# A change to a kernel

A Trainium2 kernel in raw Bass. Each change is traced through the code before it is run; then its result is given, and at the end why.

## The inputs

From the reference program:

~~~python
D_MODEL = 1024
BATCH = 1
SEQ = 512
DEPTH = 1
DEC_BATCH = 8
DEC_SEQ = 8
PAST_LEN = 2048
PAGE_SIZE = 128
CONV_DIM = 512
CONV_WIDTH = 31
N_HEADS = 8
QK_NOPE = 64
QK_ROPE = 32
QK_HEAD = QK_NOPE + QK_ROPE
V_HEAD = 64
Q_LORA = 384
KV_LORA = 256
ROPE_BASE = 10000.0
SCALE = QK_HEAD ** -0.5
Q_BLOCK = 128
D_FF = 2816
EPS = 1e-6
IN_SPLITS = (2 * CONV_DIM,
             2 * CONV_DIM + Q_LORA,
             2 * CONV_DIM + Q_LORA + KV_LORA,
             2 * CONV_DIM + Q_LORA + KV_LORA + QK_ROPE,
             2 * CONV_DIM + Q_LORA + KV_LORA + QK_ROPE + D_MODEL)
IN_COLS = 2 * CONV_DIM + Q_LORA + KV_LORA + QK_ROPE + 2 * D_MODEL
kernel_name = 'macaron_conv_mla_gated_hybrid_step'
~~~

The reference program's inputs, by name, type and shape:

~~~text
x_prompt: float32 [1, 512, 1024]
x_sample: float32 [8, 8, 1024]
cache_ckv: float32 [1, 160, 128, 256]
cache_kpe: float32 [1, 160, 128, 32]
state_conv: float32 [1, 8, 30, 512]
page_table: int32 [8, 16]
norm_ffn1: float32 [1, 1024]
ffn1_w_gu: float32 [1, 1024, 5632]
ffn1_w_down: float32 [1, 2816, 1024]
norm_mix: float32 [1, 1024]
w_in: float32 [1, 1024, 3744]
conv_w: float32 [1, 31, 512]
conv_b: float32 [1, 512]
conv_ln_g: float32 [1, 512]
conv_ln_b: float32 [1, 512]
w_conv_out: float32 [1, 512, 1024]
q_a_norm: float32 [1, 384]
w_uq: float32 [1, 384, 768]
kv_a_norm: float32 [1, 256]
w_uk: float32 [1, 256, 8, 64]
w_uv: float32 [1, 256, 8, 64]
q_head_norm: float32 [1, 96]
k_head_norm: float32 [1, 96]
w_attn_out: float32 [1, 512, 1024]
w_out: float32 [1, 1024, 1024]
norm_ffn2: float32 [1, 1024]
ffn2_w_gu: float32 [1, 1024, 5632]
ffn2_w_down: float32 [1, 2816, 1024]
~~~

## The kernel

This version passes the check below. Parts that the changes do not touch are left out, as marked.

~~~python
from contextlib import ExitStack
import numpy as np
import concourse.bass as bass
from concourse import mybir
F32 = mybir.dt.float32
F32R = mybir.dt.float32r
I32 = mybir.dt.int32
ALU = mybir.AluOpType
ACT = mybir.ActivationFunctionType
AX = mybir.AxisListType.X
ds = bass.ds
P = 128
D = 1024
KD = D // P
TP, NS, DS_ = 512, 8, 8
TS = NS * DS_
T = TP + TS
HALF = T // 2
PT_TILES = TP // P
# ... lines 20 to 27 left out
CT = C // P
W = 31
PRE = W - 1
H, DN, DR, DV = 8, 64, 32, 64
DH = DN + DR
QL, KL = 384, 256
LAT = QL + KL + DR
LATC = -(-LAT // P)
PAST, PAGE = 2048, 128
NP = PAST // PAGE
SCALE = float(DH) ** -0.5
# ... lines 39 to 42 left out
EXT = EXT_S + NS * SEG
HQ = H * DS_
# ... lines 45 to 48 left out
RAWS, HIS = 4, 2
# ... lines 50 to 73 left out
def layer(nc, x_t, cols_in, pages_t, pages_in, pages_k, state_conv, page_table, w, const, out):
    ctx = ExitStack()
    with ctx:
# ... lines 77 to 86 left out
        def sem(name):
            return ctx.enter_context(nc.semaphore(name))
# ... lines 89 to 173 left out
        s_buf = place("s_buf", [P, 2, NP + 1, HQ], F32, S2 + 4 * CT * EXT)
        cT_hi = place("cT_hi", [P, 2, 2 * KL], F32R, S2 + 22656)
        cT_lo = place("cT_lo", [P, 2, 2 * KL], F32R, S2 + 26752)
# ... lines 177 to 181 left out
        c_nat = place("c_nat", [P, 2, NP, KL + DR], F32, A0)
        assert 8 * NP * (KL + DR) <= S1 - A0
# ... lines 184 to 187 left out
        RING = 8
        c_ring = place("c_ring", [P, RING, KL], F32, S3)
        kpeT = place("kpeT", [P, 2, P], F32, rstd_at)
# ... lines 191 to 198 left out
        p_two = place("p_two", [P, NP + 1, 2, HQ], F32R, ring_at)
        PAGE_COLS = KL + 2
        HI_SLOT = 2080
        c_hi = [place(f"c_hi{j}", [P, 2, PAGE_COLS], F32R, at) for j, at in enumerate((
            ring_at + 4 * (NP + 1) * 2 * HQ, hi_at, hi_at + HI_SLOT, tb_at + 4 * NS * NP))]
        c_lo = place("c_lo", [P, 2, NP, KL + DR], F32R, A0)
# ... lines 205 to 228 left out
        def up_block(f, u):
            return early_rows if isinstance(u, int) and u == 0 else up_rows
# ... lines 231 to 237 left out
        def x_part(t):
            return next(i for i, (a, b) in enumerate(X_PARTS) if a <= t < b)
# ... lines 240 to 254 left out
        gate_in, up_in = [sem(f"gate_in{b}") for b in range(2)], sem("up_in")
        w7_sum, w7_hi, w7_lo, up2_lo, w7_used = (sem(n) for n in ("w7_sum", "w7_hi", "w7_lo", "up2_lo", "w7_used"))
        part_read, c_done, gate_act, plain_lo_done = (sem(n) for n in ("part_read", "c_done", "gate_act", "plain_lo_done"))
# ... lines 258 to 264 stand in the diff
        pool_step = sem("pool_step")
        ss_done, lat_inv, lat_root, lat_norm, kpe_done = (sem(n) for n in ("ss_done", "lat_inv", "lat_root", "lat_norm", "kpe_done"))
        q_roped, head_sq, head_red, q_gained, k_full, head_inv, head_root = (sem(n) for n in (
# ... lines 268 to 270 left out
        half_used, y_gated = sem("half_used"), sem("y_gated")
        masked, maxed, den_done = sem("masked"), sem("maxed"), sem("den_done")
# ... lines 273 to 280 stand in the diff
            return c_ring[:, at:at + 2, :].rearrange("p t c -> p (t c)")
        ct_hi, ct_lo = sem("ct_hi"), sem("ct_lo")
        page_mm, page_sq, page_red = (sem(n) for n in ("page_mm", "page_sq", "page_red"))
        pe_scored, scores_copied, scores_read = (sem(n) for n in ("pe_scored", "scores_copied", "scores_read"))
        q_hi_done, q_split = sem("q_hi_done"), sem("q_split")
        kpe_sq, kpe_red, kinv_done, kroot_done, new_copied, max_done, max_tr, diag_done, max_mm, shifted, p_done, p_summed, pages_used, lat_mm, lat_scaled, lat_tr, lat_read = (
            sem(n) for n in ("kpe_sq", "kpe_red", "kinv_done", "kroot_done", "new_copied", "max_done", "max_tr", "diag_done",
                             "max_mm", "shifted", "p_done", "p_summed", "pages_used", "lat_mm", "lat_scaled", "lat_tr", "lat_read"))
# ... lines 289 to 302 left out
        def stage(eng, h):
            for m, (dst, src) in enumerate(((q_head, q_nat), (k_head, k_nat))):
                inv = head_ss[:, m, 0:PT_TILES, ds(h, 1)].broadcast_to([P, PT_TILES, DH])
                ins = eng.tensor_tensor(dst[:, :, :], src[:, 0:PT_TILES, ds(h, 1), :].rearrange("p i h d -> p i (h d)"), inv, ALU.mult)
            ins.then_inc(staged, 1)
# ... lines 308 to 342 left out
        def of(u, m, c):
            return m * u + c if isinstance(u, int) else u[0] * (2 * m) + (m * u[1] + c)
        def set_uses(f, u, b, more):
            return 32 * (f * ((SEVEN[0] + 1 - b) // 2) + more) + (16 * (u - b) if isinstance(u, int) else u[0] * 32 + 16 * (u[1] - b))\
                if isinstance(u, int) else u[0] * 32 + (16 * (u[1] - b) + 32 * (f * ((SEVEN[0] + 1 - b) // 2) + more))
# ... lines 348 to 357 left out
        def load_chunk(sp, n, r, src, k0, k1, col, width, wait=True):
# ... lines 359 to 362 left out
            for a, b in ((k0, mid), (mid, k1)):
                sp.dma_start(dst[:, a - k0:b - k0, :], src[:, a:b, ds(col, width)]).then_inc(w_in_sem[r], 16)
        def arrived(n, r):
            return 32 * (n // RAWS + 1) if isinstance(n, int) else (n - r) * (32 // RAWS) + 32
# ... lines 367 to 371 left out
        def split_lo(pool, n, r, size):
            pool.wait_ge(w_hi_done, n + 1)
            for c in range(4):
                part = slice(c * size // 4, (c + 1) * size // 4)
                ins = pool.tensor_tensor(w_lobuf[:, r, part], w_rawbuf[:, r, part],
                                         w_hibuf[:, r % HIS, part].bitcast(F32), ALU.subtract)
            ins.then_inc(w_lo_done, 1)
        def half_product(pe, r, s, h, kts, hi, lo):
            for i, k in enumerate(kts):
# ... lines 381 to 383 left out
                for j, (a, b) in enumerate(((wh, hi), (wh, lo), (wl, hi))):
# ... lines 385 to 387 left out
        def product(pe, r, s, kts, hi, lo, width=P, w0=0, first=True, last=True, wait_k=None):
            for i, k in enumerate(kts):
# ... lines 390 to 394 left out
                for j, (a, b) in enumerate(((wh, hi), (wh, lo), (wl, hi))):
# ... lines 396 to 401 left out
        assert LAT - KEY_TILE * P == DR
        def key_parts(n):
            return w_hibuf[:, n % HIS, 0:2 * KD * DR].rearrange("p (k j c) -> p k j c", j=2, c=DR)
        def key_raw(n):
            return w_rawbuf[:, n % RAWS, 0:KD * DR].rearrange("p (k c) -> p k c", c=DR)
        def sequences(eng, seq):
            seq(0, 0, 1, False, True)
            with eng.Fori(0, NS // 2 - 2) as i:
# ... lines 410 to 412 left out
            seq(NS - 2, 0, NS // 2, True, True)
            seq(NS - 1, 1, NS // 2, True, False)
# ... lines 415 to 421 stand in the diff
            return not isinstance(s, int) or s <= STACKED
# ... lines 423 to 429 stand in the diff
            if stacked(r + 1):
# ... lines 431 to 436 stand in the diff
            return (s, t) if isinstance(s, int) else (None, t)
        def kpe_page(s, g):
# ... lines 439 to 450 left out
        def k_cols(b):
            return slice(SQ, KQ) if b == 0 else slice(0, KN)
        def s_cols(b):
            return slice(0, SQ) if b == 0 else slice(KN, KQ)
        def q_cols_of(b):
            return slice(0, SQ) if b == 0 else slice(SQ + KN, KQ + SQ)
        def queries(s):
            return q_lat[:, :, ds(s, 1), :, :].rearrange("p k s h q -> p k (s h q)")
        @block.sync
        def _(sp):
# ... lines 461 to 487 left out
            def load_seven(f, wv, u, b):
                col = of(u, P, PLAIN[f] * P)
                first = isinstance(u, int)
                for slot, k0 in ((GATE1, 0), (GATE2, KH)):
# ... lines 492 to 494 left out
                    sp.dma_start(dst, wv[:, k0:k0 + KH, ds(col, P)]).then_inc(gate_in[b], 16)
                if not first or u or f:
                    sp.wait_ge(up2_lo, unit_sums(f, u, 1, 0))
                for half, k0 in enumerate((0, KH)):
                    dst = up_block(f, u)[:, half, :].rearrange("p (k c) -> p k c", c=P)
                    sp.dma_start(dst, wv[:, k0:k0 + KH, ds(of(u, P, PLAIN[f] * P + DFF), P)]).then_inc(up_in, 16)
# ... lines 501 to 559 left out
            sp.dma_start(out["kpe_s"][0].rearrange("s t c -> (s t) c"), lat[0:TS, PT_TILES, QL + KL:LAT]).then_inc(stored, 16)
            sp.wait_ge(rows_done, 2 * NT)
            sp.dma_start(pages[:, :], page_table.rearrange("(a s) p -> a (s p)", a=1)).then_inc(state_in, 16)
# ... lines 563 to 613 stand in the diff
            sp.wait_ge(ct_lo, NS * PAIRS)
            sp.dma_start(w_uv[:, :, :], w["w_uv"][0].rearrange("(k p) h d -> p k (h d)", p=P)).then_inc(late_in, 16)
            sp.wait_ge(page_mm, NS * NP)
            sp.wait_ge(pe_scored, NS * (NP // 4))
# ... lines 618 to 636 left out
            for h in range(2):
                half = slice(h * HALF, (h + 1) * HALF)
                sp.wait_ge(x_done, 4 * KD + h)
                sp.dma_start(yv[:, KD - 1, half], xT[:, KD - 1, half]).then_inc(stored, 16)
            sp.wait_ge(stored, 16 * (CT + 5) + 16 * (KD + 1))
        @block.gpsimd
        def _(pool):
# ... lines 644 to 647 left out
            for n in range(2):
                pool.wait_ge(w_hi_done, n + 1)
                for c in range(4):
                    part = slice(c * KD * P // 4, (c + 1) * KD * P // 4)
                    pool.tensor_tensor(w_lobuf[:, n, part], w_rawbuf[:, n, part], w_hibuf[:, n, part].bitcast(F32), ALU.subtract)\
# ... lines 653 to 670 left out
            pool.tensor_tensor(key_parts(n)[:, :, 1, :], key_raw(n), key_parts(n)[:, :, 0, :].bitcast(F32), ALU.subtract).then_inc(w_lo_done, 1)
            pool.wait_ge(w_lo_done, n_gate)
            pool.tensor_tensor(add_parts[:, :], ident[0:2 * DR, 0:DR], ident[0:2 * DR, DR:2 * DR], ALU.add)
# ... lines 674 to 676 left out
            for c in range(4):
                part = slice(c * KD * P // 4, (c + 1) * KD * P // 4)
                ins = pool.tensor_tensor(w_lobuf[:, n_gate % RAWS, part], w_rawbuf[:, n_gate % RAWS, part],
                                         w_hibuf[:, n_gate % HIS, part].bitcast(F32), ALU.subtract).then_inc(w_piece, 1)
# ... lines 681 to 689 left out
            def link(ins):
                steps[0] += 1
                ins.then_inc(pool_step, 1)
# ... lines 693 to 700 left out
            pool.sem_inc(pages_used, EARLY_PAIRS)
            for i in range(NT):
# ... lines 703 to 705 left out
                pool.tensor_copy(k_nat[0:n, i, :, DN:DH], lat[0:n, i, None, QL + KL:LAT].broadcast_to([n, H, DR])).then_inc(k_full, 1)
# ... lines 707 to 730 left out
            pool.memset(s_buf[TS:P, :, NP, :], MASKED).then_inc(filled, 1)
            pool.wait_ge(filled, 5)
            for part in (p_two[TS:P, NP, :, :], new_hi[TS:P, :], new_lo[TS:P, :]):
# ... lines 734 to 741 left out
            pool.tensor_tensor(new_lo[0:TS, :], c_new[:, :], new_hi[0:TS, 0:KL].bitcast(F32), ALU.subtract).then_inc(filled, 1)
            pool.wait_ge(filled, 17)
            def split_pair(r, b, j):
                two = slice(2 * j, 2 * j + 2)
                pool.wait_ge(p_done, high_made(r, j))
# ... lines 747 to 771 stand in the diff
            for t in range(1, KD):
                n = n_merge + t
                split_lo(pool, n, n % RAWS, KD * P)
# ... lines 775 to 780 left out
        def _(act):
# ... lines 782 to 788 left out
            def x_parts(v, t, c, gain, x_hi=x_hi):
                act.wait_ge(x_done, t + (KD * v + 1))
                act.wait_ge(acc_done, t + (KD * v - 1))
                tile = xT[:, ds(t, 1), :]
                act.activation(sq[:, c % 2:c % 2 + 1, :], tile, ACT.Square).then_inc(sq_done, 1)
                act.activation(x_hi[:, ds(t, 1), :], tile, ACT.Copy, scale=cols[:, ds(t + gain, 1)]).then_inc(xh_done, 1)
# ... lines 795 to 805 left out
            def weight_hi(f, u, b, slot):
                if isinstance(u, int) and u == 1:
                    act.wait_ge(w_used, (n_ffn1_up, n_ffn2_up)[f] + 2 * PLAIN[f])
                elif not (isinstance(u, int) and u == 0):
# ... lines 810 to 820 left out
            def first_part(f, u):
                act.wait_ge(w7_used, unit_sums(f, u, 7, 1))
                if f or not (isinstance(u, int) and u == 0):
# ... lines 824 to 828 left out
            def seven(f, u, b, nxt):
                for slot in HI_ORDER[:2]:
                    weight_hi(f, nxt, 1 - b, slot)
                first_part(f, u)
                for slot in HI_ORDER[2:]:
                    weight_hi(f, nxt, 1 - b, slot)
# ... lines 835 to 943 left out
            def gate(g, q0=q_gate):
                act.wait_ge(unit_read, g + (q0 + 1))
                act.activation(gates[:, ds(g, 1), :], gates[:, ds(g, 1), :], ACT.Sigmoid).then_inc(sigmoid_done, 1)
# ... lines 947 to 955 left out
            def link(ins):
                steps[0] += 1
                ins.then_inc(act_step, 1)
# ... lines 959 to 974 left out
            for i in range(NT):
                n = P if i < PT_TILES else TS
                for m, src in enumerate((q_nat, k_nat)):
# ... lines 978 to 994 left out
            def pT_copy(h, g):
                b0, b1, bank = GROUPS[g]
                act.wait_ge(prob_tr, h * 3 + (g + 1))
                if g == 0 and not (isinstance(h, int) and h == 0):
# ... lines 999 to 1001 left out
            def exps(h, half):
                act.wait_ge(bias_done, h * 2 + (half + 1))
                for qi in (2 * half, 2 * half + 1):
                    act.activation(prob[:, qi, 0:(qi + 1) * P], score_tile(qi), ACT.Exp,
                                   bias=small[:, 1, qi:qi + 1], scale=SCALE, accum_out=small[:, 2, qi:qi + 1]).then_inc(exp_done, 1)
            def q_copy(h):
                act.wait_ge(head_tr, h + 1)
                if not (isinstance(h, int) and h == 0):
# ... lines 1010 to 1035 left out
            act.activation(w_ukT[:, :, :].rearrange("p h c -> p (h c)"), ps[0:DN, 2:6, :].rearrange("p b n -> p (b n)"), ACT.Copy).then_inc(ukT_done, 1)
            act.wait_ge(pv_done, H)
            act.activation(kq_hi[:, :, :, SQ:KQ], w_uk[:, :, :].rearrange("p k (g c) -> p k g c", g=2), ACT.Copy).then_inc(q_hi_done, 1)
# ... lines 1039 to 1045 stand in the diff
            act.wait_ge(prep_mm, 1)
            pages_hi(0, 0)
            act.activation(q_lat[:, 1].rearrange("p s h q -> p h s q"), ps[:, 4, :].rearrange("p (h s q) -> p h s q", h=H, s=NS), ACT.Copy).then_inc(prep_lat, 1)
            act.wait_ge(prep_lat, 2)
            queries_hi(0, 0)
            def soft_act(r, b):
                act.wait_ge(kinv_done, r + 1)
                act.activation(k_inv[:, :, :], k_inv[:, :, :], ACT.Sqrt).then_inc(kroot_done, 1)
                act.activation(s_buf[0:TS, b, NP, :], s_new[:, ds(r, 1), :, :].rearrange("p s h q -> p (s h q)"), ACT.Copy).then_inc(new_copied, 1)
                yield
                act.wait_ge(shifted, r + 1)
                for half in range(2):
                    t = slice(half * NP // 2, (half + 1) * NP // 2)
                    last = half == 1
                    if stacked(r + 1):
                        act.activation(p_two[:, t, 0, :], s_buf[:, b, t, :], ACT.Exp, scale=SCALE)
                        if last:
                            act.activation(p_two[0:TS, NP, 0, :], s_buf[0:TS, b, NP, :], ACT.Exp, scale=SCALE)
                    ins = act.activation(s_buf[:, b, t, :], s_buf[:, b, t, :], ACT.Exp, scale=SCALE)
                    if last:
                        ins = act.activation(s_buf[0:TS, b, NP, :], s_buf[0:TS, b, NP, :], ACT.Exp, scale=SCALE)
# ... lines 1067 to 1073 stand in the diff
                soft = soft_act(s - 1, 1 - b) if prev else None
                for pp in range(NP // 2):
                    if pp + 1 < NP // 2 or nxt:
                        pages_hi(s, pp + 1)
                    if pp == 4 and nxt:
                        queries_hi(s + 1, 1 - b)
                    for u in range(2):
# ... lines 1081 to 1083 left out
                        act.activation(s_buf[:, b, t, :].rearrange("p (g c) -> p g c", g=2), ps[:, n:n + 2, s_cols(b)], ACT.Copy).then_inc(scores_copied, 1)
# ... lines 1085 to 1087 left out
                        if not (isinstance(s, int) and s == 0 and t < 2):
                            act.wait_ge(page_red, s * NP + (t - 1))
                        act.activation(sq[:, u, 0:H * DN].rearrange("p (g c) -> p g c", g=2), ps[:, n:n + 2, k_cols(b)], ACT.Square).then_inc(page_sq, 1)
                        if prev and t in (1, 8, 9):
                            next(soft)
                        if prev and stacked(s):
                            if 2 <= t < 2 + EARLY_PAIRS:
                                pair_high(s - 1, 1 - b, t - 2, uses + (b - 1))
                            if t - LATE_AT in (0, 1):
                                for j in range(2):
                                    pair_high(s - 1, 1 - b, EARLY_PAIRS + 2 * (t - LATE_AT) + j, uses + (b - 1))
# ... lines 1099 to 1109 left out
                    if not nxt:
# ... lines 1111 to 1159 left out
        def _(pe):
# ... lines 1161 to 1371 left out
            def prob_transposes(h, g):
# ... lines 1373 to 1376 left out
                elif not (isinstance(h, int) and h == 0):
# ... lines 1378 to 1382 left out
            def values(h, bank=PV_BANK):
                if not (isinstance(h, int) and h == 0):
                    pe.wait_ge(o_done, h)
                for g, (b0, b1, _) in enumerate(GROUPS):
                    pe.wait_ge(probT_done, h * 3 + (g + 1))
                    for b in range(b0, b1):
                        i, k = blocks[b]
                        mm = pe.matmul(ps[:, bank, i * DV:(i + 1) * DV], probT[:, b, :], v_nat[:, k, ds(h * DV, DV)], start=k == 0, stop=k == i)
# ... lines 1391 to 1431 left out
            pe.transpose(ps[0:DR, 6, 0:TS], k_nat[0:TS, PT_TILES, 0, DN:DH], ident[0:TS, 0:TS]).then_inc(prep_tr, 1)
# ... lines 1433 to 1438 left out
            def new_scores():
# ... lines 1440 to 1443 left out
                pe.matmul(ps[0:TS, 7, :], kpeT_new[:, :], q_pe[0:DR, :, 0, :], start=False, stop=True)\
                    .then_inc(prep_mm, 1)
            def soft_pe(r, b):
# ... lines 1447 to 1449 left out
                yield
                pe.wait_ge(diag_done, r + 1)
# ... lines 1452 to 1457 stand in the diff
                            t = 2 * j + u
                            two = p_two[:, t].rearrange("p h n -> p (h n)")
                            pe.matmul(ps[:, 7, 0:PAGE_COLS], two, c_hi[j % EARLY_PAIRS][:, u, :], start=t == 0, stop=False)
                            mm = pe.matmul(ps[:, 7, 0:KL], two, page_lo(b, t), start=False, stop=False)
                        mm.then_inc(pages_used, 1)
                        if j < PAIRS - 1:
                            yield
                    two = p_two[:, NP].rearrange("p h n -> p (h n)")
                    pe.matmul(ps[:, 7, 0:KL], two, new_lo[:, :], start=False, stop=False)
                    pe.matmul(ps[:, 7, 0:PAGE_COLS], two, new_hi[:, :], start=False, stop=True).then_inc(lat_mm, 1)
# ... lines 1468 to 1478 left out
                pe.wait_ge(p_done, exp_made(r, 1))
                for t in range(NP):
                    mm = pe.matmul(ps[0:HQ, 7, 0:KL], s_buf[:, b, t, :], c_nat[:, b, t, 0:KL], start=t == 0, stop=False)
                    if t % 2:
                        mm.then_inc(pages_used, 1)
                pe.matmul(ps[0:HQ, 7, 0:KL], s_buf[0:TS, b, NP, :], c_new[:, :], start=False, stop=False)
                pe.wait_ge(p_summed, r + 1)
                pe.matmul(ps[0:HQ, 7, KL:KL + 1], den_sum[:, :], ones[:, 0:1], start=False, stop=False)
                pe.matmul(ps[0:HQ, 7, KL:KL + 1], s_buf[0:TS, b, NP, :], ones[0:TS, 0:1], start=False, stop=True).then_inc(lat_mm, 1)
# ... lines 1488 to 1494 left out
            def kpe_scores(s, g):
                pe.wait_ge(kpe_in[g % 2], (s * 2 + (g // 2 + 1)) * 64)
                if isinstance(s, int) and s == 0 and g == 0:
# ... lines 1498 to 1500 left out
                pe.matmul(ps[:, PEB, 0:4 * HQ], kpeT[:, g % 2, :], q_pe[:, ds(s, 1), :, :].rearrange("p s j n -> p (s j n)"), start=True, stop=True)\
                    .then_inc(pe_scored, 1)
            def pe_seq(s, b, uses, prev, nxt):
                soft = soft_pe(s - 1, 1 - b) if prev else None
                for pp in range(NP // 2):
                    g = pp // 2
                    if prev and not stacked(s) and pp in (6, 7):
# ... lines 1508 to 1510 left out
                    for u in range(2):
                        t = 2 * pp + u
                        if u == 0:
                            pe.wait_ge(ct_lo, s * (NP // 2) + (pp + 1))
                        if t == 0:
                            pe.wait_ge(q_hi_done, s + 2)
                        if not (isinstance(s, int) and s == 0 and t < 2):
# ... lines 1518 to 1522 left out
                        if prev and stacked(s):
                            for _ in range({12: 4, 15: 4}.get(t, 0)):
                                next(soft)
                        cols = slice(SQ * b, SQ * b + KQ)
                        for k in range(2):
                            c = (2 * u + k) * P
                            hi, lo = cT_hi[:, pp % 2, c:c + P], cT_lo[:, pp % 2, c:c + P]
                            if prev and k == 1 and t in ((7, 8, 15) if stacked(s) else (7, 8)):
# ... lines 1531 to 1562 left out
            pe.wait_ge(ct_lo, NS * NP // 2)
# ... lines 1564 to 1600 left out
        def _(dve):
            dve.sem_inc(x_done, KD)
            dve.sem_inc(unit_read, 4)
            def x_low(v, t, c, gain, hi, lo):
                dve.wait_ge(xh_done, t + (KD * v + 1))
                dve.scalar_tensor_tensor(lo[:, ds(t, 1), :], xT[:, ds(t, 1), :], cols[:, ds(t + gain, 1)],
                                         hi[:, ds(t, 1), :].bitcast(F32), op0=ALU.mult, op1=ALU.subtract).then_inc(xl_done, 1)
# ... lines 1608 to 1619 left out
            def weight_sums(f, u, b):
# ... lines 1621 to 1629 left out
                dve.tensor_tensor(raw[:, DIF, 1, :], raw[:, GATE1, 1, :], rows[:, 0, :], ALU.subtract).then_inc(w7_sum, 1)
                dve.wait_ge(w7_sum, unit_sums(f, u, 4, 1))
                dve.tensor_tensor(raw[:, SUM_G, 1, :], raw[:, SUM_U, 1, :], raw[:, GATE1, 1, :], ALU.subtract).then_inc(w7_sum, 1)
            def last_weight_sum(f, u, b):
                raw = w7_raw[b]
                dve.wait_ge(w7_sum, unit_sums(f, u, 4, 3))
                dve.tensor_tensor(raw[:, REST, 1, :], raw[:, GATE2, 1, :], raw[:, SUM_G, 1, :], ALU.subtract).then_inc(w7_sum, 1)
            def weight_low(f, u, b, slot):
                dve.wait_ge(w7_sum, unit_sums(f, u, 4, 3 if slot == GATE1 else 4))
                dve.wait_ge(w7_hi, unit_sums(f, u, 7, HI_ORDER.index(slot) + 1))
                dve.tensor_tensor(w7[b][:, slot, 1, :], w7_raw[b][:, slot, 1, :], w7[b][:, slot, 0, :].bitcast(F32), ALU.subtract).then_inc(w7_lo, 1)
            def up2_low(f, u, b):
                dve.wait_ge(w7_sum, unit_sums(f, u, 4, 1))
                dve.wait_ge(w7_hi, unit_sums(f, u, 7, HI_ORDER.index(UP2) + 1))
                dve.tensor_tensor(w7[b][:, UP2, 1, :], up_block(f, u)[:, 1, :], w7[b][:, UP2, 0, :].bitcast(F32), ALU.subtract).then_inc(up2_lo, 1)
            dve.wait_ge(rows_in, 2 * 16)
            for t in range(KD):
                dve.wait_ge(xh_done, t + 1)
                dve.scalar_tensor_tensor(x2_lo[:, t, :], xT[:, t, :], cols[:, G_FFN1 + t:G_FFN1 + t + 1], x2_hi[:, t, :].bitcast(F32),
                                         op0=ALU.mult, op1=ALU.subtract).then_inc(xl_done, 1)
# ... lines 1650 to 1690 left out
            def tokens_sum(f, i):
# ... lines 1692 to 1695 left out
                dve.tensor_tensor(xs_raw[:, out, 1], xs_raw[:, x, 1], xs_raw[:, z, 1], ALU.subtract).then_inc(xs_sum, 1)
            def tokens_low(f, blk):
                dve.wait_ge(xs_sum, 4 * f + 4)
                dve.wait_ge(xs_hi, 7 * f + {GATE1: 1, GATE2: 2, REST: 3, DIF: 4, SUM_U: 5, SUM_G: 6, UP2: 7}[blk])
                dve.tensor_tensor(xs[:, blk, 1], xs_raw[:, blk, 1], xs[:, blk, 0].bitcast(F32), ALU.subtract).then_inc(xs_lo, 1)
# ... lines 1701 to 1723 left out
            def hidden(f, u):
# ... lines 1725 to 1728 left out
                dve.tensor_tensor(a[:, ds(t, 1), :], ta[:, None, :], tb[:, None, :], ALU.mult).then_inc(a_made, 1)
# ... lines 1730 to 1761 left out
            def hidden_low(f, t):
                dve.wait_ge(ah_done, FT * f + t + 1)
                dve.tensor_tensor(a_lo[:, t, :], a[:, t, :], a_hi[:, t, :].bitcast(F32), ALU.subtract).then_inc(al_done, 1)
            def plain_low(n0, n):
                r = (n0 + n) % RAWS
                dve.wait_ge(w_hi_done, n0 + n + 1)
                dve.tensor_tensor(w_lobuf[:, r, 0:KD * P], w_rawbuf[:, r, 0:KD * P], w_hibuf[:, r % HIS, 0:KD * P].bitcast(F32), ALU.subtract)                    .then_inc(plain_lo_done, 1)
# ... lines 1769 to 1822 left out
            def tap(ct, k, done):
# ... lines 1824 to 1826 left out
                if done is None:
                    dve.tensor_scalar(dst, src, cw, cols[:, ds(ct + G_CB, 1)], ALU.mult, ALU.add).then_inc(conv_p_step, 1)
# ... lines 1829 to 1891 left out
            def link(ins):
                steps[0] += 1
                ins.then_inc(dve_step, 1)
# ... lines 1895 to 1963 left out
            def k_copy(h):
                dve.wait_ge(head_tr, h + 1)
                if not (isinstance(h, int) and h == 0):
# ... lines 1967 to 1974 left out
            def bias(h, half):
                two = slice(2 * half, 2 * half + 2)
                dve.wait_ge(maxed, h * PT_TILES + 2 * half + 2)
                dve.tensor_scalar(small[:, 1, two], small[:, 0, two], -SCALE, None, ALU.mult).then_inc(bias_done, 1)
# ... lines 1979 to 1990 left out
            def inverse_sums(h):
                dve.wait_ge(exp_done, h * PT_TILES + PT_TILES)
                if not (isinstance(h, int) and h == 0):
                    dve.wait_ge(o_done, h)
                dve.reciprocal(den_inv[:, :], small[:, 2, :]).then_inc(den_done, 1)
            def outputs(h, bank=PV_BANK):
                dve.wait_ge(pv_done, h + 1)
                dve.wait_ge(den_done, h + 1)
                dst = o_nat[:, 0:PT_TILES, ds(h * DV, DV)]
# ... lines 2000 to 2023 left out
            dve.tensor_copy(rope_rep[:, :, :, :], q_new[:, :, None, DN:DH].broadcast_to([TS, H, 4, DR])).then_inc(prep_q, 1)
# ... lines 2025 to 2032 left out
            def rope_queries(j):
                rows = slice(j * DR, (j + 1) * DR)
                return dve.tensor_copy(q_pe[rows, :, j, :].rearrange("p s (h q) -> p h s q", q=DS_),
                                       ps[rows, 7, :].rearrange("p (h s q) -> p h s q", h=H, s=NS))
            dve.wait_ge(q_hi_done, 1)
            for k in range(2):
# ... lines 2039 to 2047 stand in the diff
                rope_queries(j)
            dve.wait_ge(prep_tr, 4)
            dve.tensor_copy(kpeT_new[:, :], ps[0:DR, 6, 0:TS]).then_inc(prep_copied, 1)
            dve.wait_ge(prep_mm, 1)
            dve.tensor_copy(q_lat[:, 0].rearrange("p s h q -> p h s q"), ps[:, 2, :].rearrange("p (h s q) -> p h s q", h=H, s=NS)).then_inc(prep_lat, 1)
            def queries_lo(s, b):
                dve.wait_ge(q_hi_done, s + 2)
                for k in range(2):
# ... lines 2056 to 2062 stand in the diff
                dve.wait_ge(prep_mm, 2)
                new = s_new[:, :, :, :]
                link(dve.tensor_tensor(new, ps[0:TS, 7, :].rearrange("p (s h q) -> p s h q", h=H, q=DS_),
                                       head_ss[0:TS, 1, PT_TILES, None, :, None].broadcast_to([TS, NS, H, DS_]), ALU.mult))
                dve.tensor_tensor(new, new, new_mask[:, :, None, :].broadcast_to([TS, NS, H, DS_]), ALU.add).then_inc(ready_new, 1)
            def soft_dve(r, b):
                def own(ins, k):
                    ins.then_inc(soft_step, 1)
                    dve.wait_ge(soft_step, r * SOFT + k)
                dve.wait_ge(kpe_sq, r + 1)
                dve.tensor_reduce(kpe_ss[:, :], c_nat[:, b, :, KL:KL + DR], AX, ALU.add).then_inc(kpe_red, 1)
# ... lines 2074 to 2081 left out
                sv = s_buf[:, b, 0:NP, :].rearrange("p t (h q) -> p (t h) q", q=DS_)
# ... lines 2083 to 2087 left out
                dve.tensor_reduce(mx[:, :], s_buf[:, b, :, :].rearrange("p t n -> p n t"), AX, ALU.max).then_inc(max_done, 1)
# ... lines 2089 to 2095 left out
                dve.tensor_tensor(s_buf[:, b, 0:NP, :], s_buf[:, b, 0:NP, :], m.broadcast_to([P, NP, HQ]), ALU.subtract)
                dve.tensor_tensor(s_buf[0:TS, b, NP, :], s_buf[0:TS, b, NP, :], ps[0:TS, 7, 0:HQ], ALU.subtract).then_inc(shifted, 1)
                yield
                if stacked(r + 1):
# ... lines 2100 to 2105 left out
                else:
                    dve.wait_ge(p_done, exp_made(r, 1))
                    dve.tensor_reduce(den_sum[:, :], s_buf[:, b, 0:NP, :].rearrange("p t n -> p n t"), AX, ALU.add).then_inc(p_summed, 1)
# ... lines 2109 to 2114 left out
                for k in range(2):
                    ins = dve.tensor_copy(o_all[k][:, :, ds(r, 1), :].rearrange("p h s q -> p h (s q)"),
                                          ps[:, 7, k * HQ:(k + 1) * HQ].rearrange("p (h q) -> p h q", h=H))
                    if k == 0 and not stacked(r + 1):
                        ins.then_inc(soft_step, 1)
                ins.then_inc(lat_read, 1)
# ... lines 2121 to 2130 left out
            def ln_centre(c):
                dve.wait_ge(ln_mean, 3)
                dve.tensor_tensor(y[:, c, :], y[:, c, :], ln_stat[:, :], ALU.subtract).then_inc(ln_centred, 1)
# ... lines 2134 to 2148 left out
                dve.tensor_tensor(y[:, c, :], y[:, c, :], ln_stat[:, :], ALU.mult).then_inc(ln_done, 1)
            def y_low(c):
                dve.wait_ge(yh_done, c + 1)
# ... lines 2152 to 2163 stand in the diff
                        queries_lo(s + 1, 1 - b)
                    if isinstance(s, int) and s == 0:
                        if pp == 3:
# ... lines 2167 to 2171 left out
                    elif not isinstance(s, int):
                        for _ in range((0, 0, 0, 1, 1, 2, 2, 0)[pp]):
                            late_tap(s * PER + (EARLY - PER + next(taps)))
                    if prev and not stacked(s) and pp in (6, 7):
# ... lines 2176 to 2188 left out
                    if not nxt and pp in (1, 2, 4, 5):
                        ln_scale((1, 2, 4, 5).index(pp))
                    if not nxt and pp == 7:
# ... lines 2192 to 2194 left out
                    for u in range(2):
# ... lines 2196 to 2198 left out
                        if prev and stacked(s) and t == NP - 2:
                            next(soft)
                    if pp % 2:
                        g = pp // 2
                        dve.wait_ge(pe_scored, s * 4 + (g + 1))
                        dve.wait_ge(scores_copied, s * NP + 4 * (g + 1))
                        sv = s_buf[:, b, 4 * g:4 * g + 4, :]
                        dve.tensor_tensor(sv, ps[:, PEB, 0:4 * HQ].rearrange("p (t n) -> p t n", t=4), sv, ALU.add).then_inc(scores_read, 1)
                    if prev and stacked(s) and pp == 7:
# ... lines 2208 to 2237 left out
            for c in range(CT):
# ... lines 2239 to 2241 left out
                dve.tensor_tensor(oT_lo[:, c, TP:T], ps[:, 2 * s + 1, 0:TS], oT_hi[:, c, TP:T].bitcast(F32), ALU.subtract).then_inc(unit_read, 1)
            for t in range(KD):
# ... lines 2244 to 2252 left out
                dve.tensor_tensor(m_lo[:, t, :], ta[:, :], m_hi[:, t, :].bitcast(F32), ALU.subtract).then_inc(ml_done, 1)
# ... lines 2254 to 2268 left out
            for h in range(2):
                dve.wait_ge(w_used, n_ffn2_down + 2 * KD + h)
                half = xT[:, KD - 1, h * HALF:(h + 1) * HALF]
                dve.scalar_tensor_tensor(half, unit((KD - 1) % 4)[:, h], 0.5, half, op0=ALU.mult, op1=ALU.add).then_inc(x_done, 1)
# ... lines 2273 to 2280 left out
def laid_out(inputs):
# ... lines 2282 to 2285 left out
    pages_t = ckv.transpose(0, 2, 1).reshape(-1, KL // P, P, PAGE).transpose(0, 2, 1, 3).reshape(-1, P, KL)
# ... lines 2287 to 2307 left out
~~~

## The check

Each version is built for the chip and then run in the instruction-level simulator with its race detector on. The run must end, and the outputs must be finite and agree with the reference within bounds. A version can fail by a data race, a semaphore race, a deadlock, NaN or inf, wrong values, a read of memory that it has not written, or a refusal by the build. The simulator fills memory that was never written with NaN and refuses most reads of bytes that still belong to an earlier tile.

## Change 1, to the kernel above

~~~diff
--- before.py
+++ after.py
@@ -258,7 +258,7 @@
         sigmoid_done = sem("sigmoid_done")
         conv_p_step, conv_s_step = sem("conv_p_step"), sem("conv_s_step")
         small_in, late_in = sem("small_in"), sem("late_in")
-        split_made = sem("split_made")
+        split_made, p_low = sem("split_made"), sem("p_low")
         filled = sem("filled")
         dve_step = sem("dve_step")
         act_step = sem("act_step")
@@ -273,8 +273,8 @@
         prep_q, prep_tr, prep_copied, prep_mm, prep_lat, ready_new, uk_split = (sem(n) for n in (
             "prep_q", "prep_tr", "prep_copied", "prep_mm", "prep_lat", "ready_new", "uk_split"))
         ukT_done = sem("ukT_done")
-        nat_in = [[sem(f"nat_in{b}{g}") for g in range(NP // 4)] for b in range(2)]
-        ring_in = [sem(f"ring_in{g}") for g in range(2)]
+        nat_in = [sem(f"nat_in{b}") for b in range(2)]
+        ring_in = [sem(f"ring_in{j}") for j in range(RING // 2)]
         kpe_in = [sem(f"kpe_in{g}") for g in range(2)]
         def ring_pair(pp):
             at = (2 * pp + RING // 2) % RING
@@ -415,7 +415,7 @@
         STACKED = NS - 2
         SOFT = 6
         PAIRS, EARLY_PAIRS = NP // 2, len(c_hi)
-        SPLITS = PAIRS + 2
+        SPLITS = PAIRS
         HIGHS = PAIRS + 2
         LATE_AT = 11
         def stacked(s):
@@ -423,7 +423,7 @@
         def page_lo(b, t):
             return c_lo[:, b, t, 0:KL]
         def pair_made(r, j):
-            return r * SPLITS + (EARLY_PAIRS + 1 if j < EARLY_PAIRS else j + 3)
+            return r * SPLITS + (j + 1)
         def high_made(r, j):
             return r * HIGHS + (j + 1 if j < EARLY_PAIRS else j + 3)
         def exp_made(r, half):
@@ -431,6 +431,9 @@
                 return r * HIGHS + (EARLY_PAIRS + 1 + half)
             return STACKED * HIGHS + (r - STACKED) * 2 + (1 + half)
         PEB = 6
+        def pages_lo(eng, s, pp):
+            eng.wait_ge(ct_hi, s * PAIRS + (pp + 1))
+            eng.tensor_tensor(cT_lo[:, pp % 2, :], ring_pair(pp), cT_hi[:, pp % 2, :].bitcast(F32), ALU.subtract).then_inc(ct_lo, 1)
         LN_MEAN, LN_VAR = (NS - 3, 8), (NS - 2, 10)
         THIRD = T // 3
         def at(s, t):
@@ -563,51 +566,63 @@
             sp.wait_ge(state_in, 16 * (CT + 1))
             def page_of(s, t):
                 return sp.value_load(pages[0:1, ds(s * NP + t, 1)], min_val=0, max_val=pages_t.shape[0] - 1)
-            def load_ring(g, found):
-                for u, page in enumerate(found):
-                    sp.dma_start(c_ring[:, (4 * g + u + RING // 2) % RING, :], pages_t[ds(page, 1), :, :].rearrange("a p c -> (a p) c"))\
-                        .then_inc(ring_in[g % 2], 16)
-            def load_rows(b, g, found):
-                for u, page in enumerate(found):
-                    sp.dma_start(c_nat[:, b, 4 * g + u, :], pages_in[ds(page, 1), :, :].rearrange("a p c -> (a p) c")).then_inc(nat_in[b][g], 16)
-            def load_kpe(g, found):
-                for u, page in enumerate(found):
-                    sp.dma_start(kpeT[u * DR:(u + 1) * DR, g % 2, :], pages_k[ds(page, 1), :, :].rearrange("a d t -> (a d) t")).then_inc(kpe_in[g % 2], 16)
-            def load_pages(s, b, used=None):
-                for g in range(NP // 4):
-                    found = [page_of(s, 4 * g + u) for u in range(4)]
-                    sp.wait_ge(ct_lo, s * PAIRS + (2 * g - 2))
-                    load_ring(g, found)
+            def load_ring(s, pp):
+                for u in range(2):
+                    sp.dma_start(c_ring[:, (2 * pp + u + RING // 2) % RING, :], pages_t[ds(page_of(s, 2 * pp + u), 1), :, :].rearrange("a p c -> (a p) c"))\
+                        .then_inc(ring_in[pp % (RING // 2)], 16)
+            def load_rows(s, b, pp):
+                for t in (2 * pp, 2 * pp + 1):
+                    sp.dma_start(c_nat[:, b, t, :], pages_in[ds(page_of(s, t), 1), :, :].rearrange("a p c -> (a p) c")).then_inc(nat_in[b], 16)
+            def load_kpe(s, g):
+                for u in range(4):
+                    sp.dma_start(kpeT[u * DR:(u + 1) * DR, g % 2, :], pages_k[ds(page_of(s, 4 * g + u), 1), :, :].rearrange("a d t -> (a d) t"))\
+                        .then_inc(kpe_in[g % 2], 16)
+            def load_pair(s, b, pp, uses=None):
+                sp.wait_ge(ct_lo, s * PAIRS + (pp - 3))
+                load_ring(s, pp)
+                if uses is not None or pp >= PAIRS // 2:
+                    at_s, at_b, q = (s, b, pp - PAIRS // 2) if pp >= PAIRS // 2 else (s - 1, 1 - b, pp + PAIRS // 2)
+                    if uses is not None:
+                        sp.wait_ge(pages_used, uses + (q + 1 - (PAIRS if pp < PAIRS // 2 else 0)))
+                    load_rows(at_s, at_b, q)
+                if pp == 1:
+                    sp.wait_ge(pe_scored, s * (NP // 4) - 2)
+                    load_kpe(s - 1, 3)
+                elif pp % 2:
+                    load_kpe_group(s, (pp - 3) // 2)
+            def load_kpe_group(s, g):
+                if not (isinstance(s, int) and s == 0 and g < 2):
                     sp.wait_ge(pe_scored, s * (NP // 4) + (g - 1))
-                    load_kpe(g, found)
-                    if used is not None:
-                        sp.wait_ge(pages_used, used + 2 * (g + 1))
-                    load_rows(b, g, found)
+                load_kpe(s, g)
             sp.wait_ge(rows_done, 2 * NT + PT_TILES)
-            found = [page_of(0, u) for u in range(4)]
-            load_ring(0, found)
-            load_kpe(0, found)
+            for pp in range(2):
+                load_ring(0, pp)
+            load_kpe(0, 0)
             sp.wait_ge(prep_q, 1)
-            load_rows(0, 0, found)
-            for g in (1, 2):
-                load_rows(0, g, [page_of(0, 4 * g + u) for u in range(4)])
+            for pp in range(6):
+                load_rows(0, 0, pp)
             sp.wait_ge(prep_tr, 2)
             sp.wait_ge(uk_split, 1)
-            found = [page_of(0, 4 + u) for u in range(4)]
-            load_ring(1, found)
-            load_kpe(1, found)
-            load_rows(0, 3, [page_of(0, 12 + u) for u in range(4)])
-            for g in (2, 3):
-                found = [page_of(0, 4 * g + u) for u in range(4)]
-                sp.wait_ge(ct_lo, 2 * g - 2)
-                load_ring(g, found)
-                sp.wait_ge(pe_scored, g - 1)
-                load_kpe(g, found)
+            for pp in range(2, 4):
+                load_ring(0, pp)
+            load_kpe(0, 1)
+            for pp in range(6, PAIRS):
+                load_rows(0, 0, pp)
+            for pp in range(4, PAIRS):
+                sp.wait_ge(ct_lo, pp - 3)
+                load_ring(0, pp)
+            load_kpe_group(0, 2)
             sp.wait_ge(prep_mm, 2)
-            load_pages(1, 1)
+            for pp in range(PAIRS):
+                load_pair(1, 1, pp)
             with sp.Fori(1, NS // 2) as i:
                 for b in range(2):
-                    load_pages(i * 2 + b, b, i * (2 * PAIRS) + (EARLY_PAIRS + PAIRS * (b - 2)))
+                    for pp in range(PAIRS):
+                        load_pair(i * 2 + b, b, pp, i * (2 * PAIRS) + (EARLY_PAIRS + PAIRS * (b - 2)))
+            for pp in range(PAIRS // 2, PAIRS):
+                sp.wait_ge(pages_used, EARLY_PAIRS + PAIRS * (NS - 3) + pp + 1)
+                load_rows(NS - 1, 1, pp)
+            load_kpe_group(NS - 1, 3)
             sp.wait_ge(lat_mm, STACKED)
             for t in range(2):
                 load_merge(t)
@@ -747,25 +762,19 @@
                 pool.tensor_tensor(c_lo[:, b, two, 0:KL], c_nat[:, b, two, 0:KL],
                                    c_hi[j % EARLY_PAIRS][:, :, 0:KL].bitcast(F32), ALU.subtract)\
                     .then_inc(split_made, 1)
-            def probabilities_low(r, b, half):
-                t = slice(half * NP // 2, (half + 1) * NP // 2)
-                pool.wait_ge(p_done, exp_made(r, half))
-                ins = pool.tensor_tensor(p_two[:, t, 1, :], s_buf[:, b, t, :], p_two[:, t, 0, :].bitcast(F32), ALU.subtract)
-                if half:
-                    ins = pool.tensor_tensor(p_two[0:TS, NP, 1, :], s_buf[0:TS, b, NP, :], p_two[0:TS, NP, 0, :].bitcast(F32), ALU.subtract)
-                ins.then_inc(split_made, 1)
             def squares(s, b, uses, prev, nxt):
-                if prev and stacked(s):
-                    for j in range(EARLY_PAIRS):
-                        split_pair(s - 1, 1 - b, j)
-                    for half in range(2):
-                        probabilities_low(s - 1, 1 - b, half)
-                    for j in range(EARLY_PAIRS, PAIRS):
-                        split_pair(s - 1, 1 - b, j)
+                later = not (isinstance(s, int) and s == 0)
+                for pp in range(PAIRS):
+                    if later and pp < PAIRS - 1:
+                        pages_lo(pool, s, pp + 1)
+                    if prev and stacked(s):
+                        for j in ((), (), (0, 1), (2, 3), (), (), (4, 5), (6, 7))[pp]:
+                            split_pair(s - 1, 1 - b, j)
+                if later and nxt:
+                    pages_lo(pool, s, PAIRS)
                 if not nxt:
                     split_lo(pool, n_merge, n_merge % RAWS, KD * P)
-                for g in range(NP // 4):
-                    pool.wait_ge(nat_in[b][g], uses * 64)
+                pool.wait_ge(nat_in[b], uses * (16 * NP))
                 k = c_nat[:, b, :, KL:KL + DR]
                 pool.tensor_tensor(k, k, k, ALU.mult).then_inc(kpe_sq, 1)
             sequences(pool, squares)
@@ -1039,7 +1048,7 @@
             def queries_hi(s, b):
                 act.activation(kq_hi[:, :, :, q_cols_of(b)], queries(s).rearrange("p k (g c) -> p k g c", g=2), ACT.Copy).then_inc(q_hi_done, 1)
             def pages_hi(s, pp):
-                act.wait_ge(ring_in[pp // 2 % 2], (s * 2 + (pp // 4 + 1)) * 64)
+                act.wait_ge(ring_in[pp % (RING // 2)], (s * 2 + (pp // 4 + 1)) * 32)
                 if not (isinstance(s, int) and s == 0 and pp < 2):
                     act.wait_ge(page_mm, s * NP + (2 * pp - 2))
                 act.activation(cT_hi[:, pp % 2, :], ring_pair(pp), ACT.Copy).then_inc(ct_hi, 1)
@@ -1067,7 +1076,7 @@
                     ins.then_inc(p_done, 1)
                     yield
             def pair_high(r, b, j, uses):
-                act.wait_ge(nat_in[b][j // 2], uses * 64)
+                act.wait_ge(nat_in[b], uses * (16 * NP))
                 act.wait_ge(pages_used, r * PAIRS + (j + 1))
                 act.activation(c_hi[j % EARLY_PAIRS][:, :, 0:KL], c_nat[:, b, 2 * j:2 * j + 2, 0:KL], ACT.Copy).then_inc(p_done, 1)
             def act_seq(s, b, uses, prev, nxt):
@@ -1452,6 +1461,7 @@
                 pe.matmul(ps[:, 7, 0:HQ], ones[0:HQ, :], diag[:, :], start=True, stop=True).then_inc(max_mm, 1)
                 yield
                 if stacked(r + 1):
+                    pe.wait_ge(p_low, r + 1)
                     for j in range(PAIRS):
                         pe.wait_ge(split_made, pair_made(r, j))
                         for u in range(2):
@@ -2039,9 +2049,6 @@
                 uk = w_uk[:, k].rearrange("p (g c) -> p g c", g=2)
                 ins = dve.tensor_tensor(kq_lo[k][:, :, SQ:KQ], uk, kq_hi[:, k, :, SQ:KQ].bitcast(F32), ALU.subtract)
             ins.then_inc(uk_split, 1)
-            def pages_lo(s, pp):
-                dve.wait_ge(ct_hi, s * PAIRS + (pp + 1))
-                dve.tensor_tensor(cT_lo[:, pp % 2, :], ring_pair(pp), cT_hi[:, pp % 2, :].bitcast(F32), ALU.subtract).then_inc(ct_lo, 1)
             dve.wait_ge(prep_tr, 3)
             dve.wait_ge(filled, 4)
             for j in range(3):
@@ -2056,7 +2063,7 @@
                     q = q_lat[:, k, ds(s, 1), :, :].rearrange("p s (g h) q -> p g (s h q)", g=2)
                     ins = dve.tensor_tensor(kq_lo[k][:, :, q_cols_of(b)], q, kq_hi[:, k, :, q_cols_of(b)].bitcast(F32), ALU.subtract)
                 ins.then_inc(q_split, 1)
-            pages_lo(0, 0)
+            pages_lo(dve, 0, 0)
             dve.wait_ge(prep_lat, 2)
             queries_lo(0, 0)
             def new_scores():
@@ -2152,12 +2159,20 @@
                 dve.tensor_tensor(y_lo[:, c, :], y[:, c, :], y_hi[:, c, :].bitcast(F32), ALU.subtract).then_inc(yl_done, 1)
             def late_tap(k):
                 tap(CT - 1, k, k + AT_LOOP if not isinstance(k, int) or k else None)
+            def probabilities_low(r, b):
+                for half in range(2):
+                    t = slice(half * NP // 2, (half + 1) * NP // 2)
+                    dve.wait_ge(p_done, exp_made(r, half))
+                    dve.tensor_tensor(p_two[:, t, 1, :], s_buf[:, b, t, :], p_two[:, t, 0, :].bitcast(F32), ALU.subtract)
+                dve.tensor_tensor(p_two[0:TS, NP, 1, :], s_buf[0:TS, b, NP, :], p_two[0:TS, NP, 0, :].bitcast(F32), ALU.subtract).then_inc(p_low, 1)
             def dve_seq(s, b, uses, prev, nxt):
                 soft = soft_dve(s - 1, 1 - b) if prev else None
                 taps = iter(range(PER))
                 for pp in range(NP // 2):
-                    if pp + 1 < NP // 2 or nxt:
-                        pages_lo(s, pp + 1)
+                    if isinstance(s, int) and s == 0:
+                        pages_lo(dve, s, pp + 1)
+                    if prev and stacked(s) and pp == 5:
+                        probabilities_low(s - 1, 1 - b)
                     if prev and pp < (5 if stacked(s) else 6):
                         next(soft)
                     if pp == 4 and nxt:
~~~

### Trace

1. The diff, in order.
 - New semaphore `p_low`. `nat_in` goes from four semaphores per buffer to one. `ring_in` becomes one per pair slot (four).
 - `SPLITS` is 8; `pair_made` is `r*8+j+1`.
 - New helper `pages_lo(eng, s, pp)`: waits `ct_hi`, writes `cT_lo[:, pp % 2]`, increments `ct_lo`.
 - sync: page loads per pair (`c_ring`, `c_nat`), with `kpeT` still loaded in groups of four.
 - gpsimd: loses `probabilities_low`, gains `pages_lo` for s >= 1; `split_pair` is spread over pp.
 - scalar: new thresholds for `ring_in` and `nat_in`.
 - tensor: waits `p_low`.
 - vector: keeps `pages_lo` only for s = 0, gains `probabilities_low` at pp = 5.

2. `ring_in`. Pair pp loads two pages, 32 in total, on `ring_in[pp % 4]`; the wait is `(s*2 + (pp//4 + 1)) * 32`. At s=0, pp=0 this is 32; at pp=4 it is 64; `pages_hi(0, 8)` waits 96 on slot 0, the third use. Does a later load mix into a pending count? `load_pair` first waits `ct_lo` >= `s*PAIRS + (pp-3)`, the split of the pair four earlier, which itself followed the wait on that slot. Slot addresses `(2*pp+u+4) % 8` match `ring_pair`. This holds.

3. `c_nat` rows. For s=2i+b, uses = 8s-12. At pp=4, q=0, the wait is 8s-11 = 4+8(s-2)+1: pair 0 of sequence s-2 consumed, with the initial four from `sem_inc(pages_used, EARLY_PAIRS)`. At pp=0, q=4, sequence s-1, the wait is 8s-12+5-8 = 4+8(s-3)+5, again the right pair. For s=2, pp=3 it is 4, met at once, as buffer 1 is fresh. The tail for s=7 waits 44+pp+1, pp 4 to 7: sequence 5. Each sequence loads 16 pages, 256, so `uses * (16*NP)` is a full count. The next use waits on `pages_used`, which follows the `c_hi` copies and hence the `nat_in` wait. Intermediate counts are never waited for, as the Trainium skill's page on DMA requires. Holds.

4. `kpeT`. Group 3 of s-1 loads at pp=1 after `pe_scored` >= 4s-2, so group 1 in the same slot is finished. Groups 0, 1, 2 load at pp 3, 5, 7 after 4s-1, 4s, 4s+1. Group 3 of s=7 comes in the tail after 30. Each slot's count advances 64 at a time. No overlap shows.

5. Could gpsimd and sync block each other? `squares(s)` waits for rows that `load_pair(s+1, 0..3)` finishes; the last needs `ct_lo` >= 8(s+1). Gpsimd runs pages 1 to 7 and `pages_lo(pool, s, PAIRS)` before that wait, so the count is already 8(s+1)+1. No cycle there.

6. Splits against the tensor engine. `pair_high` for pair 4 at scalar t=11 waits `pages_used` for pair 0, consumed at tensor t=12. That step needs `ct_lo` of pair 6, made by gpsimd at pp=5 from `pages_hi(s, 6)` at scalar t=10, ahead of t=11. It needs splits 0 to 3, done at pp 2 and 3, and `p_low`. Pair 7's low half is made at gpsimd pp=6 before splits 4 and 5, so tensor t=14 does not wait on them. No deadlock.

7. `probabilities_low` on vector. It waits `p_done` for both exp halves (`r*10+5`, `r*10+6`), which scalar issues at t=8 and t=9. Those need `shifted`, from the soft steps at vector pp 0 to 4, and `page_red` up to t=8, from pp=4. The third instruction increments `p_low` behind two earlier ones on the same FIFO queue. Overwrite of `s_buf` by scalar in the following sequence at t=0 comes after a `page_sq` wait chain through `page_red` of t=13, later than pp=5. Operands are SBUF only. Closed.

8. `ct_lo` totals: vector gives 1+8, gpsimd 8 each for s=1 to 6 and 7 for s=7: 9+48+7 = 64 = NS*PAIRS. The count is right, but two engines now increment it. Are the ninth and tenth increments ordered?
 - Ninth: vector at s=0, pp=7, `pages_lo(dve, 0, 8)`, waiting `ct_hi` >= 9.
 - Tenth: gpsimd `pages_lo(pool, 1, 1)`, waiting `ct_hi` >= 10.
 Both `ct_hi` increments come from scalar. The tenth `pages_hi(1, 1)` waits `ring_in[1]` and `page_mm` >= 1*16+2*1-2 = 16, the end of tensor sequence 0, which needs only `ct_lo` >= 8.

9. Does vector's ninth reach gpsimd by another road? Scalar at t=15 waits `page_red` >= 14, which is vector t=13, pp=6. The ninth `pages_lo` is first in the pp=7 body, after that increment. The ring load for (1,1) waits `ct_lo` >= 8+1-3 = 6. Gpsimd's `squares(0)` waits only `nat_in[0]`. None of the printed lines carries the ninth to gpsimd; tensor's PSUM waits at 1518 to 1522 and scalar's 1081 to 1087 are left out.

10. Consequence. Tensor at s=1, pp=0 waits `ct_lo` >= 9 for `cT_lo` slot 0. With vector late, gpsimd's increment for slot 1 makes the count 9 while slot 0 is unfinished. `load_pair(1, 1, 4)` waits the same value before reusing that ring slot. The wait can be met by either increment. The engines run independently and synchronise only through semaphores, as the Trainium skill's architecture page says. Likely timing has vector finish first, but no printed line enforces it.

11. From s=1 on, gpsimd alone increments, so the exposure is only at this handover. The removed vector waits on `ct_hi` do not expose `queries_lo`, which has its own `q_hi_done` wait; that scalar write follows `pages_hi(s, 5)` and its `page_mm` wait.

12. Weighing: loads, counts and the probability move all close. The remaining fault is the unordered pair of `ct_lo` increments from vector and gpsimd at the end of sequence 0. The forecast is a semaphore race there; a pass remains possible should an unprinted wait order them.

Verdict before the run: it fails with a semaphore race (chance of passing: 36 in 100).

### Result

The version failed with a semaphore race.

~~~text
SemaphoreRace: Pool (I-4266) increments semaphore 202:ct_lo from 9 to 10 and is not ordered after PE (I-10290)'s wait for it >= 9, which can be met by DVE (I-15726) (incremented it to 9) and also by this update: on hardware the wait may pass after either.
~~~

## Trying a fix

Steps 8 to 10 found this: the tensor engine's wait for `ct_lo` >= 9 counts vector's ninth increment, while gpsimd's, from 9 to 10, is unordered after either. Gpsimd must wait for vector's ninth before `pages_lo(pool, 1, 1)`; that also covers `load_pair(1, 1, 4)`, which waits for 9.

~~~diff
--- before.py
+++ after.py
@@ -778,4 +778,6 @@
                 k = c_nat[:, b, :, KL:KL + DR]
                 pool.tensor_tensor(k, k, k, ALU.mult).then_inc(kpe_sq, 1)
+                if not later:
+                    pool.wait_ge(ct_lo, PAIRS + 1)
             sequences(pool, squares)
             for t in range(1, KD):
~~~

Vector alone makes counts 1 to 9, so the new wait orders every gpsimd increment after them. It follows `kpe_sq` of sequence 0. Vector's ninth needs `pages_hi(0, 8)`, whose ring load and `page_mm` count of 14 need no gpsimd work from sequence 1, so no cycle shows. The remaining risk is a second fault in the reworked loads or splits that this race hid; their printed counts close. Chance of passing: 82 in 100.

The patched version passed the check.

The pass bears out the missing order between the two engines' increments; the patched version was not run on a chip. The patch cures the fault: every Pool increment now follows DVE's last. It keeps the whole change and gives up only Pool's freedom to split pair 1 of sequence 1 before that. A wait for `s * PAIRS + pp` inside `pages_lo`, ahead of its `tensor_tensor`, would also serve; no run tested it.

## Why change 1 failed

Rule (drawn from the message and the passing patch): a second engine's increment that could also help meet a wait meant for the first engine's must be ordered after that wait, or after the increments which that wait counted. Before the change DVE made every `ct_lo` increment, in its own order. A chip could be harmed: with DVE late, `load_pair(1, 1, 4)` could overwrite the ring pair that DVE's ninth `pages_lo` still reads. PE could likewise read `cT_lo` slot 0 before DVE has written the new pair there, unless a wait in its left-out lines 1518 to 1522 holds it back. Neither interleaving was run.

The trace in hindsight. Steps 8 to 10 decided it. Step 7 is false in "`page_red` up to t=8, from pp=4": scalar at t = 9 waits `s * NP + (t - 1)`, eight reductions, so t = 0 to 7, ending at pp = 3, by step 9's own counting of one per t. Its conclusion stands. Step 9 rested partly on left-out lines in tensor and scalar; the failing run settles that they do not order the pair. Step 8's total of 64 and the load thresholds in steps 2 to 4 recount correctly, and the patched version keeps them. The run of the patched version showed no second fault.

To carry over. When work that increments one counting semaphore moves to another engine partway through, check that the new engine's first increment is ordered after the old engine's last one, or after every wait that counts that last one, so that no such wait can be met by either.
